# A change to a kernel

A Trainium2 kernel in raw Bass. Each change is traced through the code before it is run; then its result is given, and at the end why.

## The inputs

From the reference program:

~~~python
D_MODEL = 1024
BATCH = 1
SEQ = 256
DEPTH = 1
GRID_W = 64
CTX_LEN = 256
MIX_W = D_MODEL
F_GROUPS = 4
F_DIM = D_MODEL // 8
FOURIER_W = F_GROUPS * F_DIM
GDN_HEADS = 4
GDN_DK = D_MODEL // 8
GDN_DV = D_MODEL // 8
QK_W = GDN_HEADS * GDN_DK
V_W = GDN_HEADS * GDN_DV
IN_W = FOURIER_W + 2 * QK_W + 2 * V_W + 4 * GDN_HEADS
SHORT_CONV = 3
CHUNK = 64
D_FF = ((8 * D_MODEL // 3 + 127) // 128) * 128
EPS = 1e-6
DEPTH_2 = 2
Q_BLOCK = 128
ROPE_BASE = 10000.0
RET_HEADS = 4
RET_DK = 128
RET_DV = 256
RET_QK = RET_HEADS * RET_DK
RET_V = RET_HEADS * RET_DV
LRU_WIDTH = D_MODEL
LRU_BLOCKS = 8
LRU_BW = LRU_WIDTH // LRU_BLOCKS
CONV_W = 4
LRU_C = 8.0
FOX_HEADS = 8
FOX_DH = 128
FOX_W = FOX_HEADS * FOX_DH
D_FF_2 = 4 * D_MODEL
N_BRANCH = 3
SPLITS = (RET_QK, RET_QK, RET_V, RET_V, LRU_WIDTH, LRU_WIDTH, FOX_W, FOX_W, FOX_W, FOX_HEADS, N_BRANCH * D_MODEL)
D_IN = 2 * RET_QK + 2 * RET_V + 2 * LRU_WIDTH + 3 * FOX_W + FOX_HEADS + N_BRANCH * D_MODEL
def setup_inputs(seed=0):
    out = dict(first_inputs(seed))
    for name, value in second_inputs(seed + 1).items():
        if name != "x":
            out[name + "_2"] = value
    return out
def setup_inputs(seed=0):
    import zlib
    import numpy as np
    out = dict(_drawn_inputs(seed))
    spreads = {}
    factors = {'c_ctx': 3.913, 'conv_b_2': 3.066, 'lru_b_a_2': 38.095, 'lru_b_x_2': 8.0, 'ctx': 2.678}
    for name, (base, spread) in spreads.items():
        noise = np.random.default_rng([zlib.crc32(name.encode()), seed]).standard_normal(out[name].shape)
        drawn = base * np.exp(spread * noise) if base else spread * noise
        out[name] = jnp.asarray(drawn.astype(out[name].dtype))
    for name, factor in factors.items():
        out[name] = (out[name] * factor).astype(out[name].dtype)
    return out
~~~

## The kernel

This version passes the check below. Parts that the changes do not touch are left out, as marked.

~~~python
import math
from contextlib import ExitStack
import numpy as np
import concourse.bass as bass
from concourse import mybir
P = 128
D = 1024
KT = D // P
T = 256
TT = T // P
EPS = 1e-6
CH = 2048
RAW = 4
D_FF = 2816
FB = D_FF // P
GRID_W = 64
ROWS = T // GRID_W
# ... lines 18 to 20 left out
N_Q, N_KV, N_UZ = 0, 2, 6
N_OUT1, N_UP, N_DOWN = 10, 14, 36
N_LAYER = 47
(L_FQK, L_FV, L_G2, L_RQK, L_RV, L_LX, L_FOXO, L_LY, L_LRU, L_RG, L_G1, L_G0, L_RETO, L_LRUO, L_WOUT, L_MLP) = (
    0, 8, 12, 16, 20, 24, 28, 32, 36, 37, 41, 45, 49, 53, 57, 61)
LAYER_CH = 93
# ... lines 27 to 36 left out
    first = at
# ... lines 38 to 47 left out
A_TRIL, A_STR, A_LVL, A_CC, A_SC, A_CL, A_SL = 0, 128, 384, 384 + 14 * 128, 384 + 15 * 128, 384 + 16 * 128, 384 + 16 * 128 + 512
# ... lines 49 to 54 left out
def build_program(nc, io, layers=LAYERS):
# ... lines 56 to 61 left out
    with ctx:
# ... lines 63 to 70 left out
        def new(name, shape, dt=f32):
            n = 4
            for s in shape[1:]:
                n *= s
            return at(name, shape, room((n + 31) // 32 * 32), dt)
        raw = new("raw", [P, RAW, CH])
        w_hi = new("w_hi", [P, 2, CH], f32r)
        w_lo = new("w_lo", [P, 2, CH], f32r)
        x = new("x", [P, KT, T])
        room(192)
        F = [room(8192) for _ in range(4)]
        room(64)
        act_hi = [at(f"act_hi{i}", [P, KT, T], F[i], f32r) for i in range(2)]
        act_lo = [at(f"act_lo{i}", [P, KT, T], F[2 + i], f32r) for i in range(2)]
# ... lines 85 to 89 left out
        vec = new("vectors", [P, NV])
        sw = new("small_weights", [P, N_SW])
# ... lines 92 to 97 stand in the diff
        mod = new("mod", [P, 48])
        mod_ctx = new("mod_ctx", [P, 16])
        gs = new("gain_scale", [P, 4, KT])
        eps = new("eps", [P, 1])
        std = new("std", [P, T])
        rstd = new("rstd", [P, T])
        sm = new("smalls", [P, 12, 32])
        room((64 - place[0]) % 256)
        A = [room(8192) for _ in range(7)]
# ... lines 107 to 109 left out
        ps = ctx.enter_context(nc.psum_tensor("ps", [P, 8, 512], f32))
        sems = {}
        def S(name):
            if name not in sems:
                sems[name] = ctx.enter_context(nc.semaphore(name))
            return sems[name]
# ... lines 116 to 121 left out
            def mark(self, ins):
                ins.then_inc(self.sem, 1)
                self.n = self.n + 1
# ... lines 125 to 130 left out
        def bmid(ap, n):
            ap = ap.unsqueeze(1)
            return ap.to_broadcast([ap.shape[0], n, ap.shape[2]])
        def flat(ap):
            s = ap.shape
            return ap if len(s) == 2 else ap.rearrange("p a b -> p (a b)") if len(s) == 3 else ap.rearrange("p a b c -> p (a b c)")
# ... lines 137 to 169 left out
        yfd = at("yfd", [P, 8, T], A[6])
        m1 = at("m1", [P, 4, 2, P], A[2])
        Z = at("Z", [P, 2, 4, 2, P], A[1])
        norm_sq1, norm_h1 = at("norm_sq1", [P, KT, T], A[4]), at("norm_h1", [P, KT, T], A[5])
        xc = at("xc", [P, KT, T], A[3])
# ... lines 175 to 178 left out
        y1 = at("y1", [P, KT, T], A[5])
        h_up = at("h_up", [P, KT, T], F[2])
# ... lines 181 to 188 left out
        y_down = at("y_down", [P, KT, T], F[0])
        sq_down = at("sq_down", [P, KT, T], F[2])
        s01 = at("s01", [P, 2 * KT, T], A[0])
        s0, s1 = s01[:, 0:KT, :], s01[:, KT:2 * KT, :]
        s2, s3, s4, s5, s6 = (at(f"s{i}", [P, KT, T], A[i]) for i in range(2, 7))
        s7, s8 = at("s7", [P, KT, T], R[0]), at("s8", [P, KT, T], R[1])
        a4, a5, a6 = s4, s5, s6
        vtok_f, vtok_r = at("vtok_f", [P, 2, D], A[2]), at("vtok_r", [P, 2, D], R[0])
        mlp_hi = at("mlp_hi", [P, 16, T], A[0], f32r)
        mlp_lo = at("mlp_lo", [P, 16, T], A[2], f32r)
        relu = at("relu", [P, 2, 512], A[6])
        rsq = at("rsq", [P, 2, 512], A[6] + 4096)
        fox_s = at("fox_s", [P, 8, 384], A[4])
# ... lines 202 to 216 stand in the diff
            sp.dma_start(cc[:, :], io["consts_common"]).then_inc(S("cc_loaded"), 16)
            sp.dma_start(x[:, :, :], io["xT"]).then_inc(S("x_loaded"), 16)
            sp.dma_start(xc[:, :, :], io["ctxT"]).then_inc(S("ctx_loaded"), 16)
            for m in range(ADA_FIRST):
                sp.dma_start(ada_first[m], io["ada"][m]).then_inc(S(f"ada_first{m}"), 16)
# ... lines 222 to 231 left out
            with sp.Fori(1, rounds) as i:
                for s in range(RAW):
                    sp.wait_ge(S("chunk_done"), i * RAW + (s - RAW + 1))
                    load(i * RAW + s, s)
# ... lines 236 to 242 stand in the diff
        def _(pool):
# ... lines 244 to 247 left out
                pool.dma_start(ada_raw[:, m % 2, :], io["ada"][m + ADA_FIRST]).then_inc(S(f"ada_loaded{m % 2}"), 16)
# ... lines 249 to 258 stand in the diff
                    return
                if strict:
                    pe.wait_ge(S("evicted"), j)
                elif not isinstance(j, int) or j >= 2:
                    pe.wait_ge(S("evicted"), j - 1)
            def feat_chunk(wp, bank, s, ready=None):
                if ready is not None:
                    pe.wait_ge(S("act_ready"), ready - 1)
                for b in range(2):
                    for k in range(KT):
                        if ready is not None and b == 0 and k == 4:
                            pe.wait_ge(S("act_ready"), ready)
                        o = (b * KT + k) * P
# ... lines 272 to 281 stand in the diff
                return last
            def tok_chunk(wp, bank, s):
# ... lines 284 to 289 left out
            def job(fn, n0, j0, count, s, strict=False):
# ... lines 291 to 294 left out
                if count >= 8:
# ... lines 296 to 302 left out
                    if count % 4:
# ... lines 304 to 325 stand in the diff
            def ada_mm(i, bank, free=None):
                if i > 0:
                    pe.wait_ge(S("ada_out"), i if free is None else free)
# ... lines 329 to 344 left out
            def small_mm(h, col):
                for k in range(KT):
                    strip = k % 4 * 32
                    last = mm(ps[strip:strip + 32, 7, col:col + T], sw_wide[:, k, :], h[:, k, :], start=k < 4, stop=k >= 4)
                return last
# ... lines 350 to 367 left out
                last = mm(ps[:, 5, 2 * c:2 * c + 2], mod_rows[:, c * P:(c + 1) * P], sel[:, 0:2], start=True, stop=True)
# ... lines 369 to 379 stand in the diff
                n = N_KV + c
                begin(n, n)
                bank = n % 2 * 2
                if c == 0:
                    pe.wait_ge(S("evicted"), 2)
# ... lines 385 to 536 left out
            for h in range(HEADS):
                for t in range(2):
# ... lines 539 to 558 stand in the diff
            up(FB // 4 * 4, FB % 4)
            pe.wait_ge(S("mid_ready"), FB - 3)
            for o in range(KT):
                for k in range(FB):
                    i = o * FB + k
                    n, b = N_DOWN + i // 16, i % 16
                    if b == 0:
# ... lines 566 to 587 stand in the diff
                        more = {"ready": ready} if c == 0 and ready is not None else {}
                        fn((n0 + off + c) % 2, (j0 + JL(off) + c) % 2, src, **more).then_inc(S("chunk_done"), 1)
                        if c < len(after) and after[c]:
                            after[c]()
# ... lines 592 to 598 stand in the diff
# ... lines 599 to 658 left out
                def ret_tr():
# ... lines 660 to 662 left out
                    for b in range(8):
                        for t in range(2):
# ... lines 665 to 680 stand in the diff
# ... lines 681 to 686 left out
                last.then_inc(S("chunk_done"), 1)
                pe.wait_ge(S("lru_ev"), 16 * L + 4)
# ... lines 689 to 723 stand in the diff
            def prep(n, s4, s2, o=0):
                if isinstance(n, int):
# ... lines 726 to 735 left out
            def evict(dst, bank, n_done, func=ACT.Copy, scale=1.0, src=None):
                act.wait_ge(S("chunk_done"), n_done + 1)
                act_(dst, ps[:, bank, :] if src is None else src, func, scale=scale).then_inc(S("evicted"), 1)
            def job(n0, j0, count, dst, func=ACT.Copy, scale=1.0, sl=slice(0, 512), hook=None):
# ... lines 740 to 751 left out
                if looped:
                    with act.Fori(0, looped // 4) as i:
# ... lines 754 to 774 stand in the diff
                    act_(hi[:, 4 * hf:4 * hf + 4, :], src[:, 4 * hf:4 * hf + 4, :], ACT.Copy).then_inc(S("split_hi"), 1)
# ... lines 776 to 788 left out
# ... lines 789 to 806 stand in the diff
                act.wait_ge(S("chunk_done"), n + 1)
# ... lines 808 to 868 left out
            act_(m1[:, :, :, :].rearrange("p (a g) m n -> p a (g m n)", a=2), ps[:, 4:6, :], ACT.Copy).then_inc(S("four_ev"), 1)
            act.wait_ge(S("four_mm"), 2)
            act_(Z[:, :, :, :, :].rearrange("p t (a g) m n -> p (t a) (g m n)", a=2), ps[:, 4:8, :], ACT.Copy)\
                .then_inc(S("four_ev"), 1)
# ... lines 873 to 888 stand in the diff
                if not (first and c < 2):
                    act.wait_ge(S("evicted"), i + (J_UP + c - 1))
# ... lines 891 to 912 left out
            for c in range(FB % 4):
                up_steps(FB // 4 * 4, c)
            up_silu(FB // 4 * 4, FB % 4)
# ... lines 916 to 935 stand in the diff
                    for c in range(4):
                        n = n0 + off + c
                        prep(n + 2, (n + 2) % RAW, n % 2)
                        evict(dst(c), (j0 + JL(off) + c) % 2, n)
                        if c < len(after) and after[c]:
                            after[c]()
                def to(t):
                    return lambda c: flat(t[:, 2 * c:2 * c + 2, :])
# ... lines 944 to 1034 left out
                group(L_G0, to(s4), [ret_gates, hi_of(sp_ + 3, s3, act_hi[0])])
                group(L_RETO, to(s3), [gelu, tanh_gate(s5, "g1_tanh", j0 + JL(L_G1) + 4), tanh_gate(s4, "g0_tanh", j0 + JL(L_RETO)),
# ... lines 1037 to 1049 stand in the diff
                        evict(relu[:, s, :], s, i + (n + c), ACT.Relu)
                        act.wait_ge(S("mlp_sq"), e + 1)
# ... lines 1052 to 1065 stand in the diff
            tt, ts, stt = nc.vector.tensor_tensor, nc.vector.tensor_scalar, nc.vector.scalar_tensor_tensor
            red = nc.vector.tensor_reduce
            def prep(n, s4, s2):
                if isinstance(n, int) and n >= total:
                    return
                dve.wait_ge(S("hi_ready"), n + 1)
                tt(w_lo[:, s2, :], raw[:, s4, :], w_hi[:, s2, :].bitcast(f32), ALU.subtract).then_inc(S("lo_ready"), 1)
            def job(n0, count, hook=None):
                def four(i, m):
                    for c in range(m):
                        n = n0 + c + 2
                        prep(i + n, n % RAW, n % 2)
                        if hook:
                            hook(i, c)
                looped = loop_part(n0, count)
                if looped:
                    with dve.Fori(0, looped // 4) as i:
                        four(i * 4, 4)
                for r in range(looped, count, 4):
                    four(r, min(4, count - r))
            def rs(k, src, dst):
                dve.wait_ge(S("norm_std"), k + 1)
                nc.vector.reciprocal(rstd[:, :], std[:, :]).then_inc(S("norm_rstd"), 1)
                dve.wait_ge(S("norm_rstd"), k + 1)
                marks = []
                for hf in range(2):
                    o = slice(4 * hf, 4 * hf + 4)
                    order.mark(tt(dst[:, o, :], src[:, o, :], bmid(rstd[:, :], 4), ALU.mult))
                    marks.append(order.n)
                return marks
            def split_lo(e, src, hi, lo):
                for hf in range(2):
# ... lines 1098 to 1126 stand in the diff
                order(nc.vector.reciprocal(t1, t1))
# ... lines 1128 to 1145 left out
            marks = [rs(0, x, norm_h1)]
# ... lines 1147 to 1151 left out
            tt(mod[:, 0:16], both[:, 0, :], V("b_ada", 16), ALU.add).then_inc(S("mods_done"), 1)
            dve.wait_ge(S("mods_done"), 1)
# ... lines 1154 to 1162 stand in the diff
                .then_inc(S("sw_wide"), 1)
# ... lines 1164 to 1346 left out
            order(nc.vector.reciprocal(sm[:, 5, 0:8], sm[:, 5, 0:8]))
# ... lines 1348 to 1372 stand in the diff
            UP_MARKS = 8
# ... lines 1374 to 1426 left out
            up_lo(FB, FB % 2)
# ... lines 1428 to 1440 stand in the diff
                tt(sm[:, 3, 0:8], sm[:, 6, 8:16], v("lam", 8), ALU.max).then_inc(S("lam_abs"), 1)
# ... lines 1442 to 1445 left out
                dve.wait_ge(S("ada_out"), 20 + 12 * L)
# ... lines 1447 to 1453 stand in the diff
# ... lines 1454 to 1457 left out
                def group(off, after=(), n0=n0):
                    for c in range(4):
                        n = n0 + off + c
                        prep(n + 2, (n + 2) % RAW, n % 2)
                        for f in (after[c] if c < len(after) else ()):
                            f()
# ... lines 1464 to 1612 left out
                group(L_G0, [[], [ret_y], [lo_of(sp_ + 3, s3, 0)], [gelu_a, gelu_b]])
# ... lines 1614 to 1626 stand in the diff
                        dve.wait_ge(S("evicted"), i + (j + c + 1))
                        tt(rsq[:, s, :], relu[:, s, :], relu[:, s, :], ALU.mult).then_inc(S("mlp_sq"), 1)
                        dve.wait_ge(S("mlp_hi"), e + 1)
                        b = bass.ds((i + c) * 2, 2)
# ... lines 1631 to 1650 stand in the diff
# ... lines 1651 to 1662 left out
        group, second = i // (2 * size), i % (2 * size) >= size
# ... lines 1664 to 1670 left out
    norm = 1.0 / math.sqrt(T * P)
# ... lines 1672 to 1676 left out
    half = P // 2
# ... lines 1678 to 1708 left out
    for L in range(LAYERS):
        g = lambda name: np.asarray(a[name])[L]
        w = g("w_in_2")
        cut = np.cumsum([0, 512, 512, 1024, 1024, 1024, 1024, 1024, 1024, 1024, 8, 3072])
# ... lines 1713 to 1719 left out
        for hf in range(2):
# ... lines 1721 to 1733 left out
    for L in range(LAYERS):
# ... lines 1735 to 1746 left out
    for L in range(LAYERS):
# ... lines 1748 to 1765 left out
~~~

## The check

Each version is built for the chip and then run in the instruction-level simulator with its race detector on. The run must end, and the outputs must be finite and agree with the reference within bounds. A version can fail by a data race, a semaphore race, a deadlock, NaN or inf, wrong values, a read of memory that it has not written, or a refusal by the build. The simulator fills memory that was never written with NaN and refuses most reads of bytes that still belong to an earlier tile.

## Change 1, to the kernel above

~~~diff
--- before.py
+++ after.py
@@ -92,6 +92,7 @@
         sw_wide = new("small_wide", [P, KT, 32])
         cs = new("silu_c", [P, 3, KT])
         cth = new("silu_c_tanh", [P, 3 * KT])
+        junk = new("junk", [P, 1])
         cs32 = new("silu_c_wide", [P, KT, 32])
         sel = new("strip_rows", [P, 32])
         mod_raw = new("mod_raw", [P, 3, 48])
@@ -202,15 +203,15 @@
         fox_pt = at("fox_pt", [P, 8, 384], A[0])
         MAT_BANK = (4, 1)
         J_OUT1, J_UP, J_DOWN = 10, 14, 36
-        J_LAYER = 44
+        J_LAYER = 40
         def JL(o):
             return o if o <= L_LRU else o - 1
-        LAYER_J = 92
+        LAYER_J = 80
         def loop_part(n0, count):
             k = count // 4 * 4 - (4 if n0 + count + 2 > total and count % 4 == 0 else 0)
             return k if k >= 8 else 0
         def source(e):
-            return e if e < 4 else 4 + (e - 4) // 7 * 6 + ((e - 4) % 7 - ((e - 4) % 7 > 1))
+            return 0 if e == 0 else 1 + (e - 1) // 5 * 4 + (e - 1) % 5 - 1
         @block.sync
         def _(sp):
             sp.dma_start(vec[:, :], io["vecs"]).then_inc(S("vec_loaded"), 16)
@@ -236,7 +237,7 @@
             for n in range(rounds * RAW, total):
                 sp.wait_ge(S("chunk_done"), n - RAW + 1)
                 load(n, n % RAW)
-            sp.wait_ge(S("x_new"), 2 * (2 + 2 * layers))
+            sp.wait_ge(S("x_new"), 4 * (2 + 2 * layers))
             sp.dma_start(io["out"], x[:, :, :]).then_inc(S("stored"), 16)
             sp.wait_ge(S("stored"), 16)
         @block.gpsimd
@@ -249,10 +250,10 @@
         @block.tensor
         def _(pe):
             mm, tr = nc.tensor.matmul, nc.tensor.transpose
-            def mm3(out, ah, al, bh, bl, first, last):
-                mm(out, ah, bh, start=first, stop=False)
-                mm(out, ah, bl, start=False, stop=False)
-                return mm(out, al, bh, start=False, stop=last)
+            def mm3(out, ah, al, bh, bl, first, last, shared=False):
+                mm(out, ah, bh, start=first, stop=False, skip_group_check=shared)
+                mm(out, ah, bl, start=False, stop=False, skip_group_check=shared)
+                return mm(out, al, bh, start=False, stop=last, skip_group_check=shared)
             def begin(n, j, strict=False):
                 pe.wait_ge(S("lo_ready"), n + 1)
                 if j is None:
@@ -272,10 +273,22 @@
                         last = mm3(ps[:, bank, b * T:(b + 1) * T], w_hi[:, wp, o:o + P], w_lo[:, wp, o:o + P],
                                    act_hi[s][:, k, :], act_lo[s][:, k, :], k == 0, k == KT - 1)
                 return last
-            def up_chunk(wp, slot, bank):
+            def mod_chunk(wp, bank, s, m):
                 for k in range(KT):
+                    pe.wait_ge(S("mod_lo"), 8 * m + k + 1)
+                    for b in range(2):
+                        o = (b * KT + k) * P
+                        last = mm3(ps[:, bank, b * T:(b + 1) * T], w_hi[:, wp, o:o + P], w_lo[:, wp, o:o + P],
+                                   act_hi[s][:, k, :], act_lo[s][:, k, :], k + b == 0, k == KT - 1, shared=True)
+                return last
+            def up_chunk(wp, slot, bank, m=None):
+                for k in range(KT):
+                    if m is not None:
+                        pe.wait_ge(S("up_h"), k + 1)
                     mm(ps[:, bank, 0:T], raw[:, slot, k * P:(k + 1) * P], h_up[:, k, :], start=k == 0, stop=k == KT - 1)
                 for k in range(KT):
+                    if m is not None:
+                        pe.wait_ge(S("mod_lo"), 8 * m + k + 1)
                     o = (KT + k) * P
                     last = mm3(ps[:, bank, T:2 * T], w_hi[:, wp, o:o + P], w_lo[:, wp, o:o + P],
                                act_hi[1][:, k, :], act_lo[1][:, k, :], k == 0, k == KT - 1)
@@ -304,22 +317,23 @@
                         four(count // 4 * 4, count % 4)
                 else:
                     four(0, count)
-            def deep_chunk(wp, bank, s, ready=None):
+            def deep_chunk(wp, c, hf, ready=None):
                 for k in range(16):
                     if ready is not None and k >= 10 and k % 2 == 0:
                         pe.wait_ge(S("mlp_ready"), ready - 7 + k // 2)
-                    last = mm3(ps[:, bank, 0:T], w_hi[:, wp, k * P:(k + 1) * P], w_lo[:, wp, k * P:(k + 1) * P],
-                               mlp_hi[:, k, :], mlp_lo[:, k, :], k == 0, k == 15)
+                    last = mm3(ps[:, 2 + c // 2, c % 2 * T:c % 2 * T + T], w_hi[:, wp, k * P:(k + 1) * P],
+                               w_lo[:, wp, k * P:(k + 1) * P], mlp_hi[:, k, :], mlp_lo[:, k, :],
+                               k == 0 and hf == 0 and c % 2 == 0, k == 15 and hf == 1, shared=True)
                 return last
-            def norm_half(k, sq, hf):
-                pe.wait_ge(S("norm_sq"), 2 * k + hf + 1)
-                for b in range(4 * hf, 4 * hf + 4):
+            def norm_part(k, sq, q):
+                pe.wait_ge(S("norm_sq"), 4 * k + q + 1)
+                for b in (2 * q, 2 * q + 1):
                     last = mm(ps[:, 7, 0:T], omean, sq[:, b, :], start=b == 0, stop=b == KT - 1)
-                if hf == 1:
+                if q == 3:
                     last.then_inc(S("norm_ms"), 1)
             def norm(k, sq):
-                norm_half(k, sq, 0)
-                norm_half(k, sq, 1)
+                for q in range(4):
+                    norm_part(k, sq, q)
             def keep_warm(n, bank=6):
                 for _ in range(n):
                     mm(ps[:, bank, :], ident, cc[:, :], start=True, stop=True)
@@ -369,11 +383,12 @@
             last.then_inc(S("mod_mm"), 1)
             ada(0, 4)
             ada(1, 6)
-            pe.wait_ge(S("act_ready"), 2)
-            job(feat_chunk, N_Q, 0, 2, 1)
+            begin(N_Q, 0)
+            mod_chunk(N_Q % 2, 0, 1, 0).then_inc(S("chunk_done"), 1)
+            job(feat_chunk, N_Q + 1, 1, 1, 1)
             ada(2, 4)
             pe.wait_ge(S("sw_wide"), 1)
-            pe.wait_ge(S("act_ready"), 4)
+            pe.wait_ge(S("mod_lo"), 16)
             small_mm(xc, 0)
             small_mm(norm_h1, T).then_inc(S("ab_rows_mm"), 1)
             for c in range(4):
@@ -539,20 +554,24 @@
                     last = tr(ps[:, 6 + h // 2, h % 2 * T + t * P:h % 2 * T + t * P + P], o_tok[:, t, h, :], ident)
             last.then_inc(S("o_tr"), 1)
             ada(29, 2)
-            pe.wait_ge(S("act_ready"), 6)
-            job(feat_chunk, N_OUT1, J_OUT1, 3, 1, strict=True)
-            norm_half(2, norm_sq1, 0)
-            job(feat_chunk, N_OUT1 + 3, J_OUT1 + 3, 1, 1)
-            norm_half(2, norm_sq1, 1)
+            pe.wait_ge(S("act_ready"), 2)
+            pe.wait_ge(S("evicted"), J_OUT1)
+            for c in range(4):
+                begin(N_OUT1 + c, None)
+                feat_chunk((N_OUT1 + c) % 2, c, 1).then_inc(S("chunk_done"), 1)
+                if c > 0:
+                    norm_part(2, norm_sq1, c - 1)
+            norm_part(2, norm_sq1, 3)
             ada(30, 4)
             norm(3, norm_sq1)
             ada(31, 5)
-            pe.wait_ge(S("act_ready"), 8)
             def up(i, m):
                 for c in range(m):
+                    first = isinstance(i, int) and i == 0
                     pe.wait_ge(S("lo_ready"), i + (N_UP + c + 1))
-                    pe.wait_ge(S("evicted"), i + (J_UP + c - 3) if not isinstance(i, int) or i > 0 else J_UP)
-                    up_chunk((N_UP + c) % 2, (N_UP + c) % RAW, c % 4).then_inc(S("chunk_done"), 1)
+                    pe.wait_ge(S("evicted"), J_UP if first else i + (J_UP + c - 3))
+                    more = {"m": 2} if first and c == 0 else {}
+                    up_chunk((N_UP + c) % 2, (N_UP + c) % RAW, c % 4, **more).then_inc(S("chunk_done"), 1)
             up(0, 4)
             with pe.Fori(1, FB // 4) as i:
                 up(i * 4, 4)
@@ -566,22 +585,23 @@
                         pe.wait_ge(S("lo_ready"), n + 1)
                     if o == 0 and k >= FB - 3:
                         pe.wait_ge(S("mid_ready"), k + 1)
-                    if k == 0:
-                        pe.wait_ge(S("evicted"), J_DOWN + (o - 1 if o >= 1 else 0))
-                    last = mm3(ps[:, o % 2, 0:T], w_hi[:, n % 2, b * P:(b + 1) * P], w_lo[:, n % 2, b * P:(b + 1) * P],
+                    if o == 0 and k == 0:
+                        pe.wait_ge(S("evicted"), J_DOWN)
+                    last = mm3(ps[:, 2 + o // 2, o % 2 * T:o % 2 * T + T], w_hi[:, n % 2, b * P:(b + 1) * P], w_lo[:, n % 2, b * P:(b + 1) * P],
                                mid_hi1[:, k, :], mid_lo1[:, k, :], k == 0, k == FB - 1)
                     if b == 15:
                         last.then_inc(S("chunk_done"), 1)
-                if o == 5:
-                    norm_half(4, sq_down, 0)
-            norm_half(4, sq_down, 1)
-            keep_warm(9)
+                    elif o % 2 == 1 and k == FB - 1:
+                        last.then_inc(S("down_done"), 1)
+                if o % 2 == 0 and o >= 2:
+                    norm_part(4, sq_down, o // 2 - 1)
+            norm_part(4, sq_down, 3)
+            keep_warm(4)
             for L in range(layers):
                 n0, j0 = N_LAYER + L * LAYER_CH, J_LAYER + L * LAYER_J
-                ns, ar = 5 + 4 * L, 8 + 14 * L
-                keep_warm(6)
+                ns, ar = 5 + 4 * L, 2 + 10 * L
                 norm(ns, a6)
-                keep_warm(9)
+                keep_warm(4)
                 def group(fn, off, src, after=(), ready=None, n0=n0, j0=j0):
                     for c in range(4):
                         begin(n0 + off + c, j0 + JL(off) + c)
@@ -592,7 +612,8 @@
                 nlf = sm[:, 1, 0:16].rearrange("p (t h) -> p t h", t=2)
                 def ff_rows():
                     pe.wait_ge(S("sw_wide"), 2 + L)
-                    small_mm(a5, 0).then_inc(S("ff_rows_mm"), 1)
+                    pe.wait_ge(S("ff_h"), L + 1)
+                    small_mm(a6, 0).then_inc(S("ff_rows_mm"), 1)
                 def ff():
                     pe.wait_ge(S("ff_rows"), L + 1)
                     small_tr(rows, 2, 8).then_inc(S("ff_mm"), 1)
@@ -665,16 +686,18 @@
                             last = tr(ps[:, 4 + b // 2, b % 2 * T + t * P:b % 2 * T + t * P + P],
                                       o_[:, t, b // 2, b % 2 * P:b % 2 * P + P], ident)
                     last.then_inc(S("ret_tr"), 1)
-                group(feat_chunk, L_FQK, 1, ready=ar + 2)
+                begin(n0 + L_FQK, j0 + L_FQK)
+                mod_chunk((n0 + L_FQK) % 2, (j0 + L_FQK) % 2, 1, 3 + 2 * L).then_inc(S("chunk_done"), 1)
+                job(feat_chunk, n0 + L_FQK + 1, j0 + L_FQK + 1, 3, 1)
                 group(feat_chunk, L_FQK + 4, 1)
                 group(tok_chunk, L_FV, 1, [ff_rows, ff])
                 group(feat_chunk, L_G2, 1, [None, None, cum, lambda: fox_scores(0)])
                 group(feat_chunk, L_RQK, 1, [lambda: fox_scores(4)])
                 group(tok_chunk, L_RV, 1, [None, None, lambda: fox_tr(0), lambda: fox_tr(4)])
                 group(feat_chunk, L_LX, 1, [fox_out, rope])
-                group(feat_chunk, L_FOXO, 0, [None, ret_scores, ret_out], ready=ar + 4)
+                group(feat_chunk, L_FOXO, 0, [None, ret_scores, ret_out], ready=ar + 2)
                 group(feat_chunk, L_LY, 1)
-                pe.wait_ge(S("act_ready"), ar + 6)
+                pe.wait_ge(S("act_ready"), ar + 4)
                 n = n0 + L_LRU
                 begin(n, j0 + JL(L_LRU), strict=True)
                 pe.wait_ge(S("ret_o"), L + 1)
@@ -689,35 +712,37 @@
                 group(feat_chunk, L_RG, 1)
                 group(feat_chunk, L_G1, 1, [None, None, ret_tr])
                 group(feat_chunk, L_G0, 1)
-                group(feat_chunk, L_RETO, 0, ready=ar + 8)
-                group(feat_chunk, L_LRUO, 0, ready=ar + 10)
-                group(feat_chunk, L_WOUT, 1, [None, None, lambda: norm_half(ns + 1, a6, 0)], ready=ar + 12)
-                norm_half(ns + 1, a6, 1)
-                keep_warm(6)
+                group(feat_chunk, L_RETO, 0, ready=ar + 6)
+                group(feat_chunk, L_LRUO, 0, ready=ar + 8)
+                for c in range(4):
+                    n, j = n0 + L_WOUT + c, j0 + JL(L_WOUT) + c
+                    begin(n, j if c < 2 else None)
+                    feat_chunk(n % 2, c, 1, ready=ar + 10 if c == 0 else None).then_inc(S("chunk_done"), 1)
+                    if c > 0:
+                        norm_part(ns + 1, a6, c - 1)
+                norm_part(ns + 1, a6, 3)
+                keep_warm(4)
                 norm(ns + 2, a6)
-                keep_warm(9)
+                keep_warm(4)
                 for hf in range(2):
                     n = n0 + L_MLP + 16 * hf
-                    j = j0 + JL(L_MLP) + 16 * hf
+                    j = j0 + JL(L_MLP) + 8 * hf
                     if hf == 0:
                         begin(n, j)
-                        feat_chunk(n % 2, j % 2, 1, ready=ar + 14).then_inc(S("chunk_done"), 1)
+                        mod_chunk(n % 2, j % 2, 1, 4 + 2 * L).then_inc(S("chunk_done"), 1)
                         job(feat_chunk, n + 1, j + 1, 3, 1)
                         job(feat_chunk, n + 4, j + 4, 4, 1)
                     else:
                         job(feat_chunk, n, j, 8, 1)
                     all_ready = 8 * (2 * L + hf + 1)
                     pe.wait_ge(S("mlp_ready"), all_ready - 3)
-                    begin(n + 8, j + 8)
-                    deep_chunk((n + 8) % 2, (j + 8) % 2, 1, ready=all_ready).then_inc(S("chunk_done"), 1)
-                    job(deep_chunk, n + 9, j + 9, 3, 1)
-                    if hf == 0:
-                        job(deep_chunk, n + 12, j + 12, 4, 1)
-                    else:
-                        job(deep_chunk, n + 12, j + 12, 2, 1)
-                        norm_half(ns + 3, a6, 0)
-                        job(deep_chunk, n + 14, j + 14, 2, 1)
-                norm_half(ns + 3, a6, 1)
+                    for c in range(8):
+                        begin(n + 8 + c, None)
+                        deep_chunk((n + 8 + c) % 2, c, hf, ready=all_ready if c == 0 else None).then_inc(S("chunk_done"), 1)
+                        if hf == 1 and c % 2 == 0 and c >= 2:
+                            norm_part(ns + 3, a6, c // 2 - 1)
+                norm_part(ns + 3, a6, 3)
+                keep_warm(4)
         @block.scalar
         def _(act):
             act_ = nc.scalar.activation
@@ -754,21 +779,29 @@
                         four(i * 4, 4)
                 for r in range(looped, count, 4):
                     four(r, min(4, count - r))
-            def square(src, sq, hf, sem, n):
-                o = slice(4 * hf, 4 * hf + 4)
-                act.wait_ge(S(sem), n)
-                act_(sq[:, o, :], src[:, o, :], ACT.Square).then_inc(S("norm_sq"), 1)
-            def norm(k, src, sq, first=None, second=None):
-                if second is None:
-                    for hf in range(2):
-                        o = slice(4 * hf, 4 * hf + 4)
-                        act_(sq[:, o, :], src[:, o, :], ACT.Square).then_inc(S("norm_sq"), 1)
-                else:
-                    if first is not None:
-                        square(src, sq, 0, *first)
-                    square(src, sq, 1, *second)
+            def sqrt_table():
+                act_(junk[:, :], eps[:, :], ACT.Sqrt)
+            def square(src, sq, q, sem=None, n=None):
+                if sem is not None:
+                    act.wait_ge(S(sem), n)
+                act_(sq[:, 2 * q:2 * q + 2, :], src, ACT.Square).then_inc(S("norm_sq"), 1)
+            def root(k):
                 act.wait_ge(S("norm_ms"), k + 1)
                 act_(std[:, :], ps[:, 7, 0:T], ACT.Sqrt, bias=eps[:, :]).then_inc(S("norm_std"), 1)
+            def norm_x(k, src, sq, first=None):
+                for q in range(4):
+                    more = () if first is None else ("x_new", first + q)
+                    square(src[:, 2 * q:2 * q + 2, :], sq, q, *more)
+                root(k)
+            def two(ap):
+                return ap.rearrange("p (b t) -> p b t", b=2)
+            def mod_hi(m, src, sh, hi):
+                for b in range(KT):
+                    act.wait_ge(S("mod_pre"), 8 * m + b + 1)
+                    if sh is None:
+                        act_(hi[:, b, :], src[:, b, :], ACT.Copy).then_inc(S("mod_hi"), 1)
+                    else:
+                        act_(hi[:, b, :], src[:, b, :], ACT.Identity, bias=sh[:, b:b + 1]).then_inc(S("mod_hi"), 1)
             def split(e, src, hi):
                 for hf in range(2):
                     act.wait_ge(S("split_src"), 2 * source(e) + hf + 1)
@@ -789,18 +822,18 @@
             act_(cth[:, :], vec[:, 0:3 * KT], ACT.Tanh, scale=0.5).then_inc(S("c_tanh"), 1)
             act.wait_ge(S("eps_set"), 1)
             act.wait_ge(S("x_loaded"), 16)
-            norm(0, x, norm_sq1)
+            norm_x(0, x, norm_sq1)
             act.wait_ge(S("norm_rstd"), 1)
             act.wait_ge(S("ctx_loaded"), 16)
-            norm(1, xc, norm_sq1)
+            norm_x(1, xc, norm_sq1)
             act.wait_ge(S("mod_rows_mm"), 1)
             act_(mod_rows[:, :].rearrange("p (a b) -> p a b", a=4), ps[:, 1:5, :], ACT.Copy).then_inc(S("mod_rows_ev"), 1)
             prep(0, 0, 0)
             prep(1, 1, 1)
             ada(0, 4)
-            split(0, norm_h1, act_hi[1])
+            mod_hi(0, norm_h1, None, act_hi[1])
             ada(1, 6)
-            split(1, xc, act_hi[0])
+            mod_hi(1, xc, None, act_hi[0])
             for c in range(2):
                 n = N_Q + c
                 prep(n + 2, (n + 2) % RAW, n % 2)
@@ -873,16 +906,25 @@
             act.wait_ge(S("four_mm"), 3)
             act.wait_ge(S("o_ss"), 1)
             act_(yfd[:, 0:4, :].rearrange("p (a b) t -> p a (b t)", a=2), ps[:, 4:6, :], ACT.Copy).then_inc(S("split_src"), 1)
-            split(2, yfd, act_hi[1])
+            split(0, yfd, act_hi[1])
             ada(29, 2)
-            job(N_OUT1, J_OUT1, 2, lambda i: flat(y1[:, 2 * i:2 * i + 2, :]))
-            square(y1, norm_sq1, 0, "evicted", J_OUT1 + 2)
-            job(N_OUT1 + 2, J_OUT1 + 2, 2, lambda i: flat(y1[:, 2 * i + 4:2 * i + 6, :]))
-            norm(2, y1, norm_sq1, second=("evicted", J_OUT1 + 4))
+            for c in range(4):
+                n = N_OUT1 + c
+                if c < 3:
+                    prep(n + 2, (n + 2) % RAW, n % 2)
+                else:
+                    sqrt_table()
+                square(two(ps[:, c, :]), norm_sq1, c, "chunk_done", n + 1)
+            root(2)
+            prep(N_OUT1 + 5, (N_OUT1 + 5) % RAW, (N_OUT1 + 5) % 2)
             ada(30, 4)
-            norm(3, x, norm_sq1, ("x_new", 1), ("x_new", 2))
+            norm_x(3, x, norm_sq1, 1)
+            for b in range(KT):
+                act.wait_ge(S("mod_pre"), 16 + b + 1)
+                act_(h_up[:, b, :], norm_h1[:, b, :], ACT.Identity, bias=mod[:, 24 + b:25 + b]).then_inc(S("up_h"), 1)
+                act.wait_ge(S("up_h"), b + 1)
+                act_(act_hi[1][:, b, :], h_up[:, b, :], ACT.Copy).then_inc(S("mod_hi"), 1)
             ada(31, 5)
-            split(3, h_up, act_hi[1])
             def up_steps(i, c):
                 n, s, e, first = N_UP + c, c % 2, i + c, isinstance(i, int) and i == 0
                 act.wait_ge(S("chunk_done"), i + (n + 1))
@@ -916,20 +958,27 @@
             outs = 0
             for c in range(11):
                 n = N_DOWN + c
-                prep(n + 2, (n + 2) % RAW, n % 2)
-                while outs < KT and (outs * FB + FB - 1) // 16 == c:
-                    evict(y_down[:, outs, :], outs % 2, n, src=ps[:, outs % 2, 0:T])
+                if c < 9:
+                    prep(n + 2, (n + 2) % RAW, n % 2)
+                elif c == 9:
+                    sqrt_table()
+                while outs < 4 and (2 * outs * FB + 2 * FB - 1) // 16 == c:
+                    done = ("down_done", outs + 1) if outs < 3 else ("chunk_done", n + 1)
+                    square(two(ps[:, 2 + outs, :]), sq_down, outs, *done)
                     outs += 1
-                    if outs == 4:
-                        square(y_down, sq_down, 0, "evicted", J_DOWN + 4)
-            norm(4, y_down, sq_down, second=("evicted", J_DOWN + 8))
+            root(4)
+            for n in (N_LAYER, N_LAYER + 1):
+                prep(n, n % RAW, n % 2)
             for L in range(layers):
                 n0, j0 = N_LAYER + L * LAYER_CH, J_LAYER + L * LAYER_J
-                ns, sp_ = 5 + 4 * L, 4 + 7 * L
+                ns, sp_ = 5 + 4 * L, 5 * L
                 if L == 0:
                     act.dma_start(cu[:, 0:N_CB], io["consts_b"]).then_inc(S("consts_b"), 16)
-                norm(ns, x, a6, ("x_new", 4 * L + 3), ("x_new", 4 * L + 4))
-                split(sp_, a5, act_hi[1])
+                norm_x(ns, x, a6, 5 + 8 * L)
+                mod_hi(3 + 2 * L, a5, mod[:, 0:8], act_hi[1])
+                for b in range(KT):
+                    ins = act_(a6[:, b, :], a5[:, b, :], ACT.Identity, bias=mod[:, b:b + 1])
+                ins.then_inc(S("ff_h"), 1)
                 act.wait_ge(S("lam_abs"), L + 1)
                 act_(sm[:, 3, 0:8], sm[:, 3, 0:8], ACT.Exp, scale=-1.0).then_inc(S("lam_exp"), 1)
                 def group(off, dst, after=(), n0=n0, j0=j0):
@@ -1037,13 +1086,20 @@
                                        hi_of(sp_ + 4, s2, act_hi[0])])
                 group(L_LRUO, to(s7))
                 split(sp_ + 5, s0, act_hi[1])
-                group(L_WOUT, to(s5), [None, lambda: square(a5, a6, 0, "evicted", j0 + JL(L_WOUT) + 2)])
-                norm(ns + 1, a5, a6, second=("evicted", j0 + JL(L_MLP)))
-                norm(ns + 2, x, a6, ("x_new", 4 * L + 5), ("x_new", 4 * L + 6))
-                split(sp_ + 6, a5, act_hi[1])
+                for c in range(4):
+                    n = n0 + L_WOUT + c
+                    if c < 3:
+                        prep(n + 2, (n + 2) % RAW, n % 2)
+                    else:
+                        sqrt_table()
+                    square(two(ps[:, c, :]), a6, c, "chunk_done", n + 1)
+                root(ns + 1)
+                prep(n0 + L_MLP + 1, (n0 + L_MLP + 1) % RAW, (n0 + L_MLP + 1) % 2)
+                norm_x(ns + 2, x, a6, 9 + 8 * L)
+                mod_hi(4 + 2 * L, a5, mod[:, 24:32], act_hi[1])
                 for hf in range(2):
                     n = n0 + L_MLP + 16 * hf
-                    j = j0 + JL(L_MLP) + 16 * hf
+                    j = j0 + JL(L_MLP) + 8 * hf
                     def mlp_steps(i, c, n=n, j=j, hf=hf):
                         s = (j + c) % 2
                         e = 8 * (2 * L + hf) + i + c
@@ -1052,14 +1108,18 @@
                         act_(mlp_hi[:, bass.ds((i + c) * 2, 2), :], rsq[:, s, :].rearrange("p (b t) -> p b t", b=2), ACT.Copy)\
                             .then_inc(S("mlp_hi"), 1)
                     job(n, j, 8, None, hook=mlp_steps)
-                    if hf == 0:
-                        job(n + 8, j + 8, 8, lambda i: a4[:, bass.ds(i, 1), :], sl=slice(0, T))
-                    else:
-                        job(n + 8, j + 8, 4, lambda i: a5[:, i:i + 1, :], sl=slice(0, T))
-                        job(n + 12, j + 12, 1, lambda i: a5[:, i + 4:i + 5, :], sl=slice(0, T))
-                        square(a5, a6, 0, "y_sum", 2 * L + 1)
-                        job(n + 13, j + 13, 3, lambda i: a5[:, i + 5:i + 6, :], sl=slice(0, T))
-                norm(ns + 3, a5, a6, second=("y_sum", 2 * L + 2))
+                    for c in range(8):
+                        m = n + 8 + c
+                        last = hf == 1 and c >= 6
+                        if not last:
+                            prep(m + 2, (m + 2) % RAW, m % 2)
+                        elif c == 6:
+                            sqrt_table()
+                        if hf == 1 and c % 2 == 1:
+                            square(two(ps[:, 2 + c // 2, :]), a6, c // 2, "chunk_done", m + 1)
+                root(ns + 3)
+                for m in (n0 + LAYER_CH, n0 + LAYER_CH + 1):
+                    prep(m, m % RAW, m % 2)
         @block.vector
         def _(dve):
             order = Order(dve, "dve_order")
@@ -1098,29 +1158,43 @@
                     o = slice(4 * hf, 4 * hf + 4)
                     dve.wait_ge(S("split_hi"), 2 * e + hf + 1)
                     tt(lo[:, o, :], src[:, o, :], hi[:, o, :].bitcast(f32), ALU.subtract).then_inc(S("act_ready"), 1)
-            def modulate(k, e, src, dst, g, sh, hi, lo):
-                scale_shift(rs(k, src, dst), e, dst, g, sh, hi, lo)
-            def scale_shift(marks, e, dst, g, sh, hi, lo):
-                for b in range(KT):
-                    if b % 4 == 0:
-                        dve.wait_ge(S("dve_order"), marks[b // 4])
-                    ins = ts(dst[:, b, :], dst[:, b, :], g[:, b:b + 1], sh[:, b:b + 1], ALU.mult, ALU.add)
-                    if b % 4 == 3:
-                        ins.then_inc(S("split_src"), 1)
-                    else:
-                        order.mark(ins)
-                dve.wait_ge(S("split_src"), 2 * source(e) + 2)
-                split_lo(e, dst, hi, lo)
-            def residual(k, y, g):
-                marks = rs(k, y, y)
-                for b in range(KT):
-                    if b % 4 == 0:
-                        dve.wait_ge(S("dve_order"), marks[b // 4])
-                    ins = stt(x[:, b, :], y[:, b, :], g[:, b:b + 1], x[:, b, :], ALU.mult, ALU.add)
-                    if b % 4 == 3:
-                        ins.then_inc(S("x_new"), 1)
-                    else:
-                        order.mark(ins)
+            def root_done(k):
+                dve.wait_ge(S("norm_std"), k + 1)
+                nc.vector.reciprocal(rstd[:, :], std[:, :]).then_inc(S("norm_rstd"), 1)
+                dve.wait_ge(S("norm_rstd"), k + 1)
+            def pipe(m, pre, lo):
+                for b in range(KT + 2):
+                    if b < KT:
+                        pre(b).then_inc(S("mod_pre"), 1)
+                    if b >= 2:
+                        dve.wait_ge(S("mod_hi"), 8 * m + b - 1)
+                        lo(b - 2).then_inc(S("mod_lo"), 1)
+                dve.wait_ge(S("mod_lo"), 8 * m + 8)
+            def modulate(k, m, src, tmp, g, sh, hi, lo):
+                root_done(k)
+                pipe(m, lambda b: stt(tmp[:, b, :], src[:, b, :], g[:, b:b + 1], rstd[:, :], ALU.mult, ALU.mult),
+                     lambda b: stt(lo[:, b, :], tmp[:, b, :], sh[:, b:b + 1], hi[:, b, :].bitcast(f32), ALU.add, ALU.subtract))
+            def scale_shift(m, h, g, sh, hi, lo):
+                pipe(m, lambda b: ts(h[:, b, :], h[:, b, :], g[:, b:b + 1], sh[:, b:b + 1], ALU.mult, ALU.add),
+                     lambda b: tt(lo[:, b, :], h[:, b, :], hi[:, b, :].bitcast(f32), ALU.subtract))
+            def residual(k, i, bank, tmp, g):
+                root_done(k)
+                j = {0: J_OUT1, 1: J_DOWN}[i] if i < 2 else J_LAYER + (i - 2) // 2 * LAYER_J + (JL(L_WOUT) if i % 2 == 0 else LAYER_J - 4)
+                def scaled(q):
+                    tt(tmp[:, 2 * q:2 * q + 2, :], ps[:, bank + q, :].rearrange("p (b t) -> p b t", b=2), bmid(rstd[:, :], 2), ALU.mult)\
+                        .then_inc(S("evicted"), 1)
+                scaled(0)
+                for q in range(4):
+                    if q < 3:
+                        scaled(q + 1)
+                    dve.wait_ge(S("evicted"), j + q + 1)
+                    for b in (2 * q, 2 * q + 1):
+                        ins = stt(x[:, b, :], tmp[:, b, :], g[:, b:b + 1], x[:, b, :], ALU.mult, ALU.add)
+                        if b % 2 == 1:
+                            ins.then_inc(S("x_new"), 1)
+                        else:
+                            order.mark(ins)
+                dve.wait_ge(S("x_new"), 4 * i + 4)
             def softplus(dst, z, e, m, n):
                 t1, t2 = sm[:, 11, 0:n], z
                 order(ts(t1, e, 2.0, None, ALU.add))
@@ -1154,9 +1228,10 @@
             order(stt(gs[:, 0, :], mod_ctx[:, 8:16], 1.0, V("g_pre_mix", KT), ALU.add, ALU.mult))
             order(stt(gs[:, 1, :], mod[:, 8:16], 1.0, V("g_pre_mix", KT), ALU.add, ALU.mult))
             prep(0, 0, 0)
-            scale_shift(marks[0], 0, norm_h1, gs[:, 1, :], mod[:, 0:8], act_hi[1], act_lo[1])
+            dve.wait_ge(S("dve_order"), marks[1][1])
+            scale_shift(0, norm_h1, gs[:, 1, :], mod[:, 0:8], act_hi[1], act_lo[1])
             prep(1, 1, 1)
-            scale_shift(marks[1], 1, xc, gs[:, 0, :], mod_ctx[:, 0:8], act_hi[0], act_lo[0])
+            scale_shift(1, xc, gs[:, 0, :], mod_ctx[:, 0:8], act_hi[0], act_lo[0])
             dve.wait_ge(S("small_loaded"), 2 * 16)
             order(nc.vector.memset(sw_wide[:, :, :], 0.0))
             nc.vector.tensor_copy(sw_wide[:, :, 0:16], sw[:, SW_AB:SW_AB + 128].rearrange("p (k c) -> p k c", k=KT))\
@@ -1348,25 +1423,26 @@
             o3 = o_tok[:, :, :, :].rearrange("p t h n -> p (t h) n")
             tt(o3, o3, bc(sm[:, 5, 0:8], P), ALU.mult).then_inc(S("o_norm"), 1)
             dve.wait_ge(S("o_tr"), 1)
-            dve.wait_ge(S("split_src"), 5)
+            dve.wait_ge(S("split_src"), 1)
             stt(yfd[:, 4:8, :], ps[:, 6:8, :].rearrange("p a (b t) -> p (a b) t", b=2), V("g_gdn"), th_z[:, :, :],
                 ALU.mult, ALU.mult).then_inc(S("split_src"), 1)
-            dve.wait_ge(S("split_src"), 6)
-            split_lo(2, yfd, act_hi[1], act_lo[1])
+            dve.wait_ge(S("split_src"), 2)
+            split_lo(0, yfd, act_hi[1], act_lo[1])
             dve.wait_ge(S("ada_out"), 2)
             tt(mod[:, 16:24], mod_raw[:, 0, 16:24], V("b_ada", 8, 16), ALU.add).then_inc(S("mods_done"), 1)
             dve.wait_ge(S("mods_done"), 2)
             order(tt(gs[:, 0, :], mod[:, 16:24], V("g_post_mix", KT), ALU.mult))
-            job(N_OUT1, 4)
-            residual(2, y1, gs[:, 0, :])
+            job(N_OUT1, 3)
             dve.wait_ge(S("ada_out"), 8)
             tt(mod[:, 24:48], mod_raw[:, 0, 24:48], V("b_ada", 24, 24), ALU.add).then_inc(S("mods_done"), 1)
             dve.wait_ge(S("mods_done"), 3)
             order(stt(gs[:, 1, :], mod[:, 32:40], 1.0, V("g_pre_ffn", KT), ALU.add, ALU.mult))
             order(tt(gs[:, 2, :], mod[:, 40:48], V("g_post_ffn", KT), ALU.mult))
-            dve.wait_ge(S("x_new"), 2)
-            modulate(3, 3, x, h_up, gs[:, 1, :], mod[:, 24:32], act_hi[1], act_lo[1])
-            dve.wait_ge(S("act_ready"), 8)
+            residual(2, 0, 0, y1, gs[:, 0, :])
+            prep(N_UP + 1, (N_UP + 1) % RAW, (N_UP + 1) % 2)
+            root_done(3)
+            pipe(2, lambda b: stt(norm_h1[:, b, :], x[:, b, :], gs[:, 1, b:b + 1], rstd[:, :], ALU.mult, ALU.mult),
+                 lambda b: tt(act_lo[1][:, b, :], h_up[:, b, :], act_hi[1][:, b, :].bitcast(f32), ALU.subtract))
             nc.vector.memset(gpad[:, :, :, :], 0.0).then_inc(S("gpad_zero"), 1)
             order(nc.vector.memset(sw_wide[:, :, 8:16], 0.0))
             base = order.n
@@ -1428,13 +1504,12 @@
             up_silu_a(FB, (FB - 1) % 2)
             up_silu_b((FB - 1) % 2, (FB - 1) % 4, order.n)
             up_lo(FB + 1, (FB - 1) % 2)
-            job(N_DOWN, 11)
-            residual(4, y_down, gs[:, 2, :])
-            dve.wait_ge(S("x_new"), 4)
+            job(N_DOWN, 9)
+            residual(4, 1, 2, y_down, gs[:, 2, :])
             for L in range(layers):
                 n0 = N_LAYER + L * LAYER_CH
                 j0 = J_LAYER + L * LAYER_J
-                ns, sp_ = 5 + 4 * L, 4 + 7 * L
+                ns, sp_ = 5 + 4 * L, 5 * L
                 v = lambda name, n=1, i=0: V(name, n, i, L)
                 order(ts(sm[:, 6, 8:16], v("lam", 8), -1.0, None, ALU.mult))
                 order(ts(sm[:, 6, 0:8], sm[:, 6, 8:16], 0.0, None, ALU.max))
@@ -1447,7 +1522,9 @@
                 tt(mod[:, :], mod_raw[:, 1 + L, :], v("b_ada", 48), ALU.add).then_inc(S("mods_done"), 1)
                 dve.wait_ge(S("mods_done"), 4 + L)
                 order(stt(gs[:, 0, :], mod[:, 8:16], 1.0, v("g_pre_mix", KT), ALU.add, ALU.mult))
-                modulate(ns, sp_, x, a5, gs[:, 0, :], mod[:, 0:8], act_hi[1], act_lo[1])
+                for n in (n0, n0 + 1):
+                    prep(n, n % RAW, n % 2)
+                modulate(ns, 3 + 2 * L, x, a5, gs[:, 0, :], mod[:, 0:8], act_hi[1], act_lo[1])
                 order(tt(gs[:, 0, :], mod[:, 16:24], v("g_post_mix", KT), ALU.mult))
                 order(stt(gs[:, 1, :], mod[:, 32:40], 1.0, v("g_pre_mlp", KT), ALU.add, ALU.mult))
                 order(tt(gs[:, 2, :], mod[:, 40:48], v("g_post_mlp", KT), ALU.mult))
@@ -1614,13 +1691,13 @@
                 group(L_RETO, [[lru_u], [gelu_c], [lru_scan], [lru_y, lo_of(sp_ + 4, s2, 0)]])
                 group(L_LRUO, [[ret_gated], [ret_merge], [lru_merge(0)], [lru_merge(1)]])
                 split_lo(sp_ + 5, s0, act_hi[1], act_lo[1])
-                group(L_WOUT)
-                residual(ns + 1, a5, gs[:, 0, :])
-                dve.wait_ge(S("x_new"), 4 * L + 6)
-                modulate(ns + 2, sp_ + 6, x, a5, gs[:, 1, :], mod[:, 24:32], act_hi[1], act_lo[1])
+                job(n0 + L_WOUT, 3)
+                residual(ns + 1, 2 + 2 * L, 0, a5, gs[:, 0, :])
+                prep(n0 + L_MLP + 1, (n0 + L_MLP + 1) % RAW, (n0 + L_MLP + 1) % 2)
+                modulate(ns + 2, 4 + 2 * L, x, a5, gs[:, 1, :], mod[:, 24:32], act_hi[1], act_lo[1])
                 for hf in range(2):
                     n = n0 + L_MLP + 16 * hf
-                    j = j0 + JL(L_MLP) + 16 * hf
+                    j = j0 + JL(L_MLP) + 8 * hf
                     def mlp_steps(i, c, j=j, hf=hf):
                         s = (j + c) % 2
                         e = 8 * (2 * L + hf) + i + c
@@ -1631,20 +1708,8 @@
                         tt(mlp_lo[:, b, :], rsq[:, s, :].rearrange("p (b t) -> p b t", b=2), mlp_hi[:, b, :].bitcast(f32),
                            ALU.subtract).then_inc(S("mlp_ready"), 1)
                     job(n, 8, hook=mlp_steps)
-                    if hf == 0:
-                        job(n + 8, 8)
-                    else:
-                        for half in range(2):
-                            if half == 0:
-                                job(n + 8, 5)
-                            else:
-                                job(n + 13, 3)
-                            o = slice(4 * half, 4 * half + 4)
-                            dve.wait_ge(S("evicted"), j0 + LAYER_J - 4 + 4 * half)
-                            tt(a5[:, o, :], a5[:, o, :], a4[:, o, :], ALU.add).then_inc(S("y_sum"), 1)
-                dve.wait_ge(S("y_sum"), 2 * L + 2)
-                residual(ns + 3, a5, gs[:, 2, :])
-                dve.wait_ge(S("x_new"), 4 * L + 8)
+                    job(n + 8, 8 if hf == 0 else 6)
+                residual(ns + 3, 3 + 2 * L, 2, a5, gs[:, 2, :])
         return print_left
 def _constants():
     i = np.arange(P)
~~~

### Trace

1. Hunks in order.
 - `junk` [P,1] is new. `J_LAYER` goes 44→40, `LAYER_J` 92→80, and `source` is rewritten.
 - The final `x_new` target becomes 4*(2+2*layers).
 - PE gains `mod_chunk`. `deep_chunk` moves to banks 2..5, `norm_part` works in quarters on bank 7, and `up_chunk` takes `m`.
 - OUT1 and WOUT use banks 0..3, and down uses banks 2..5 with `down_done`. `ff_rows` reads `a6` after `ff_h`.
 - ACT squares straight from PSUM and gains `root`, `mod_hi` and `sqrt_table`. Preps are moved past the roots.
 - DVE gains `pipe`, and `residual` reads PSUM and raises `evicted`. `y_sum` and the `a4` sum are removed.

2. `junk`: 32 bytes before `room((64 - place[0]) % 256)`, so growth is at most 256 bytes. Only ACT writes it and nobody reads it. `eps` is read after `eps_set`. Closed: ACT writes it several times, and between two of these writes `root` waits for `norm_ms`, which PE raises after waiting for a later ACT square.

3. `evicted` totals. OUT1 is 10..13 with four `scaled` increments, giving J_UP=14. Up's 22 give J_DOWN=36. Down gives four, so 40. In a layer JL(L_WOUT)=56, and four give 60=JL(L_MLP). Then 8+0+8+4 gives 80, and `LAYER_J - 4`=76=60+16. `residual` waits j+q+1, with j=10, 36, j0+56 and j0+76. All agree. Could ACT and DVE increments mix? ACT's next eviction after each residual needs a PE chunk that follows `norm`, which needs `x_new`. No mixing.

4. `x_new`: residual i raises 4i+1..4i+4. `norm_x(3,...,1)` waits 1..4; layer L waits 5+8L.. after i=1+2L, and 9+8L.. after i=2+2L. `norm_sq` is four per norm, with k=0..4 then 5+4L..8+4L. `mod_*` is eight per m, with m=0,1,2,3+2L,4+2L in the same order on ACT and DVE. Consistent.

5. `pipe`: at step b it waits `mod_hi` ≥ 8m+b-1, which is block b-2's count, before `lo(b-2)`. ACT's copy waited for `mod_pre` of that block, so DVE's own earlier write of `tmp` is complete. PE waits `mod_lo` 8m+k+1 and gets both halves. For m=2, ACT raises `up_h`, waits for it, then writes `act_hi[1]`; PE waits `up_h` k+1 for `h_up`. Closed by these waits.

6. `mod_chunk` starts only at k=0, b=0. Does b=1 then add to stale data? The Trainium skill's PSUM page says a first matmul clears the bits of the whole 2 KiB bank over the quadrants written. Columns T..2T therefore have clear bits and b=1's first matmul overwrites. No later start clears a half already in progress. `skip_group_check` is set.

7. `deep_chunk`: c=0, hf=0 starts bank 2 and c=1 overwrites clear columns; the last, c=7, does so in bank 5. At hf=1 nothing starts, so all sums add. Between the halves PE writes banks 0 and 1 (j%2), and nothing touches 2..5. Banks 2 and 3 were last read by WOUT's residual, which precedes the x norm that PE waits for. Correct sums.

8. Down: o=1 ends at i=43 (b=11), o=3 at 87 (b=7), o=5 at 131 (b=3), each raising `down_done`; o=7 ends at 175 (b=15) and raises `chunk_done`. ACT uses `down_done` 1..3, then `chunk_done`, at c=2,5,8,10. Deadlock? PE's part 0 comes after o=2 (i=65, chunk 4). ACT prepped chunk 4 at c=2, a prep whose slot needs only chunk 2, finished at i=47. Part 1 follows i=109 (chunk 6, prepped at c=4). Part 2 follows i=153 (chunk 9, prepped at c=7); its square at c=8 needs chunk 8, done at i=143. No cycle. Banks 2 and 3 were used by up, closed by `evicted` 36.

9. Preps. OUT1: three preps reach N_UP=14, then N_UP+1 after the root on both ACT and DVE. Down: nine reach 46; 47 and 48 follow on ACT after `root(4)` and on DVE at the layer's head. WOUT: three reach L_MLP, then +1. MLP hf=1: six reach n+15, and the next layer's two come later. Every number appears once, in order, on each engine. DVE's wait `ada_out` 8 before `residual(2)` needs only ACT's `ada` steps up to number 7, which come before OUT1 and `root(2)`, so no cycle.

10. OUT1 now holds banks 0..3 until the residual, with `ada(29, 2)` before it and `ada(30, 4)` inside the window. If the second argument is the bank, as `def ada_mm(i, bank, free=None)` suggests, these are banks 2 and 4; the body of `ada` is left out. Bank 2 is next written by chunk c=2, whose `lo_ready` follows ACT's prep of N_OUT1+2, issued after ACT's `ada(29, 2)`; the skill's PSUM page calls the ScalarE queue strict FIFO. Bank 4 is outside the window. `o_tr`'s bank 7 is read before `act_ready` 2, ahead of `norm_part`.

11. Bank conflicts: ACT squares bank c while PE is in c+1 or bank 7. DVE's `scaled` follows `norm_std`, hence all squares. WOUT c=0 waits `evicted` j0+55, covering bank 0's user j0+54, and c=1 waits j0+56. The skill's rule of guarding by bank × quadrant is met. The earlier users of banks 2 and 3 in the layer lie partly in left-out lines.

12. Aliases. `norm_h1` and `y1` are both A[5]: `pipe(2)` starts after `x_new` 4, so `y1` is dead. The `gpad` memset follows `mod_lo` 24, so ACT's reads of `norm_h1` are over. `relu`/`rsq` share A[6] with `a6`: the first hf=1 square waits for deep chunk 1, and chunk 0 already waited for all `mlp_ready`. In `ns+1`, `a6` is squared one chunk earlier; WOUT chunk 0 waits `ar + 10`, after the merges.

13. `ff_h`: ACT fills `a6` from `a5` plus the shift, after root's PE read of the old `a6`. PE waits `ff_h` before `small_mm(a6, 0)`. Could a FQK or FV eviction or scratch hit A[6] first? Those destinations are left out; tiles such as `s01` (A[0], A[1]) and `vtok_f` (A[2]) suggest not. Open, with no printed conflict.

14. `source`: e=0→0, and yfd raises two. For e=1..5 it gives 0,1,2,3,4; the old one gave 1,1,2,3,4 relative to the layer's first source. Only `sp_ + 1` moves. Two of the old five shared one number, so one of them does not produce through `split_src`. The new form treats `sp_ + 1` as that one; its call is left out. The four counted sources per layer match (e=6→4, e=7→5). `act_ready`: 2, then ar+2..ar+10, agrees with five splits.

15. Forecast: the printed counts, banks and waits all close. The riskiest new access is DVE's `scaled` reading the accumulators in banks that ACT squared, closed by `dve.wait_ge(S("norm_std"), k + 1)` and the `evicted` waits on PE. Remaining doubt is `a6` before `ff_rows` and `source(sp_ + 1)`, both in unseen lines. A pass is expected.

Verdict before the run: it passes the check (chance of passing: 73 in 100).

### Result

The version passed the check. It also gave the right result on a Trainium2 chip.

## Why change 1 passed

A near version deadlocked:

~~~text
DeadlockException: Deadlock detected!
simulate(): machine quiescent with 53 timeline(s) still parked — deadlock:
  core 0 I-14225: parked on SemWait { wait: SyncWait { sync_type: semaphore, id: 117, ant_name: Some("chunk_done"), wait_mode: sem_ge_imm, wait_value: Some(47), wait_reg: None }, receive_overhead_ns: 8 }
  core 0 I-17337: parked on SemWait { wait: SyncWait { sync_type: semaphore, id: 199, ant_name: Some("hi_ready"), wait_mode: sem_ge_imm, wait_value: Some(49), wait_reg: None }, receive_overhead_ns: 7 }
[cut]
~~~

From that version to this one:

~~~diff
--- before.py
+++ after.py
@@ -590,8 +590,8 @@
                     last = mm3(ps[:, 2 + o // 2, o % 2 * T:o % 2 * T + T], w_hi[:, n % 2, b * P:(b + 1) * P], w_lo[:, n % 2, b * P:(b + 1) * P],
                                mid_hi1[:, k, :], mid_lo1[:, k, :], k == 0, k == FB - 1)
-                    if o % 2 == 1 and k == FB - 1:
+                    if b == 15:
+                        last.then_inc(S("chunk_done"), 1)
+                    elif o % 2 == 1 and k == FB - 1:
                         last.then_inc(S("down_done"), 1)
-                    elif b == 15:
-                        last.then_inc(S("chunk_done"), 1)
                 if o % 2 == 0 and o >= 2:
                     norm_part(4, sq_down, o // 2 - 1)
@@ -964,5 +964,6 @@
                     sqrt_table()
                 while outs < 4 and (2 * outs * FB + 2 * FB - 1) // 16 == c:
-                    square(two(ps[:, 2 + outs, :]), sq_down, outs, "down_done", outs + 1)
+                    done = ("down_done", outs + 1) if outs < 3 else ("chunk_done", n + 1)
+                    square(two(ps[:, 2 + outs, :]), sq_down, outs, *done)
                     outs += 1
             root(4)
~~~

The tightest place is the last matmul of the down projection. An instruction reports a block's end in one of two ways: `chunk_done` when a weight chunk is used up (b = 15), or `down_done` when an odd o finishes (k = FB - 1). The odd blocks end at i = 43, 87, 131 and 175, where b = 11, 7, 3 and 15. Only at i = 175 do both conditions hold.

The near version tested the odd block first. That matmul therefore raised `down_done`, and the eleventh down `chunk_done` was lost: the count stopped at 46, one short of N_LAYER = 47. Its message fits: one timeline is parked on `chunk_done` ≥ 47. The DVE wait `dve.wait_ge(S("hi_ready"), n + 1)` gives 49 for n = 48. The parked `chunk_done` waiter is likely ACT's `prep` of chunk 48, whose body is left out; SP's load of chunk 50 needs the same value.

In this version `if b == 15:` comes first, so the chunk is always counted. ACT's fourth square then takes `("chunk_done", n + 1)`, which is 47, instead of a fourth `down_done`. That the branch raises only one semaphore comes from the code; the missing count comes from the message. The chip run reported is of the passing version; no chip run of the near version is shown.

The trace in hindsight. Step 8 decided it: it ran all four odd blocks and found that o=7 raises `chunk_done`, which ACT's fourth square awaits.

Its phrase "its square at c=8 needs chunk 8, done at i=143" holds through ACT's order: the square's own wait is `down_done` 3, raised at i=131, but `prep(n + 2, (n + 2) % RAW, n % 2)` stands before it at c=8 and, by the step's own slot rule, needs chunk 8.

Step 10 guessed that `ada`'s second argument is the bank. Steps 11, 13 and 14 left open the earlier users of banks 2 and 3, writers of A[6] before `ff_rows`, and `source(sp_ + 1)`. The pass shows that none of these failed the check, without showing the left-out lines.

To carry over. When one instruction signals either of two semaphores through an if/elif, work out every trip where both conditions hold, and check that the signal dropped there has no waiter while the other still reaches its full count.
